# A change to a kernel

A Trainium2 kernel in Tile for eight cores. Each change is traced through the code before it is run; then its result is given, and at the end why.

## The inputs

From the reference program:

~~~python
D_MODEL = 1024
BATCH = 1
SEQ = 1024
DEPTH = 1
D_MIX = D_MODEL
D_A = D_MIX // 2
D_B = D_MIX - D_A
CHUNK = 128
H_A = 4
HD_A = D_A // H_A
H_B = 4
HD_B = D_B // H_B
CONV_W = 31
D_FF = 4 * D_MODEL
IN_COLS = 2 * D_A + 2 * D_B
EPS = 1e-6
DEPTH_2 = 2
N_A_LAYERS = DEPTH_2 // 2
N_B_LAYERS = DEPTH_2 - N_A_LAYERS
QB = 128
DA_HEAD_DIM = 64
DA_HEADS = D_MODEL // (2 * DA_HEAD_DIM)
DA_QK = DA_HEADS * 2 * DA_HEAD_DIM
DA_V = DA_HEADS * 2 * DA_HEAD_DIM
DA_IN = 2 * DA_QK + DA_V + DA_V
LAMBDA_INIT = tuple(0.8 - 0.6 * math.exp(-0.3 * l) for l in range(N_A_LAYERS))
SB_HEAD_DIM = 64
SB_HEADS = D_MODEL // SB_HEAD_DIM
SB_W = SB_HEADS * SB_HEAD_DIM
SB_IN = SB_W + SB_W
ROPE_THETA = 500000.0
ROT_DIM = DA_HEAD_DIM // 4
RMS_EPS = 1e-6
_drawn_inputs = setup_float32
def setup_float32(seed=0):
    out = dict(first_inputs(seed))
    for name, value in second_inputs(seed + 1).items():
        if name != "x":
            out[name + "_2"] = value
    return out
def setup_float32(seed=0):
    import zlib
    import numpy as np
    out = dict(_drawn_inputs(seed))
    spreads = {}
    factors = {'sgu_ln_g': 3.856,
     'sgu_ln_b': 8.0,
     'conv_ln_b': 4.939,
     'a_norm_2': 4.021,
     'a_q_norm_2': 8.0,
     'a_k_norm_2': 8.0,
     'a_lq1_2': 7.542,
     'a_lk1_2': 5.4,
     'a_lk2_2': 4.772,
     'a_subln_2': 6.245,
     'kv_norm_2': 7.005,
     'b_norm_2': 7.102}
    for name, (base, spread) in spreads.items():
        noise = np.random.default_rng([zlib.crc32(name.encode()), seed]).standard_normal(out[name].shape)
        drawn = base * np.exp(spread * noise) if base else spread * noise
        out[name] = __import__('jax').numpy.asarray(drawn.astype(out[name].dtype))
    for name, factor in factors.items():
        out[name] = (out[name] * factor).astype(out[name].dtype)
    return out
def setup_inputs():
    return {k: jnp.asarray(v).astype(jnp.bfloat16) for k, v in setup_float32(0).items()}
~~~

## The kernel

This version passes the check below.

~~~python
import math
import numpy as np
import concourse.bass as bass
import concourse.tile as tile
from concourse import mybir
from concourse.kernels.custom_comms.mesh import (
    tile_mesh_allgather_device,
    tile_mesh_alltoall_device,
)
F32 = mybir.dt.float32
BF = mybir.dt.bfloat16
FH = mybir.dt.float16
ACT = mybir.ActivationFunctionType
ALU = mybir.AluOpType
AX = mybir.AxisListType
P = 128
EPS = 1e-6
LAMBDA_INIT = 0.8 - 0.6 * math.exp(0.0)
GROUPS = [list(range(8))]
NEG = -1.0e30
def input_shard_spec():
    return {}
def kernel(tc: tile.TileContext, ins: dict, outs: list) -> None:
    nc = tc.nc
    out = outs[0]
    pid = nc.sync.partition_id()
    pos = np.arange(1024, dtype=np.float32)
    inv = np.power(np.float32(500000.0), -np.arange(8, dtype=np.float32) / np.float32(8))
    ang = pos[:, None] * inv[None, :].astype(np.float32)
    cs = np.concatenate([np.cos(ang), np.cos(ang), -np.sin(ang), np.sin(ang)], axis=1)
    cs = cs.reshape(8, 128, 32).transpose(1, 0, 2).reshape(128, 256).astype(np.float32)
    cs_t = nc.inline_tensor(np.ascontiguousarray(cs))
    halo_np = np.ones((8, 32), np.float32)
    halo_np[0] = 0.0
    halo_t = nc.inline_tensor(halo_np)
    eye_t = nc.inline_tensor(np.eye(128, dtype=np.float32))
    ii = np.arange(128)
    masks_np = np.concatenate(
        [
            np.where(ii[None, :] <= ii[:, None], 0.0, NEG),
            np.where(ii[:, None] > ii[None, :], -1.0, 0.0),
            np.where(ii[:, None] <= ii[None, :], -1.0, 0.0),
            np.where(ii[None, :] > ii[:, None], 0.0, NEG),
            np.where(ii[:, None] <= ii[None, :], 1.0, 0.0),
        ],
        axis=1,
    ).astype(np.float32)
    masks_t = nc.inline_tensor(masks_np)
    from contextlib import ExitStack
    with ExitStack() as ctx:
        const = ctx.enter_context(tc.sbuf_pool(name="const", bufs=1))
        wp = ctx.enter_context(tc.sbuf_pool(name="wp", bufs=10))
        keep = ctx.enter_context(tc.sbuf_pool(name="keep", bufs=1))
        xb = keep.tile([P, 1024], BF, name="xb")
        nc.sync.dma_start(out=xb[:], in_=ins["x"][0, bass.ds(pid * 128, 128), :])
        xh = keep.tile([32, 1024], BF, name="xh")
        nc.sync.dma_start(out=xh[:], in_=ins["x"][0, bass.ds((pid * 128 + 992) % 1024, 32), :])
        hmask = const.tile([32, 1], F32, name="hmask")
        nc.sync.dma_start(
            out=hmask[:], in_=halo_t[bass.ds(pid, 1), :].rearrange("a p -> p a")
        )
        eye = const.tile([P, P], F32, name="eye")
        nc.scalar.dma_start(out=eye[:], in_=eye_t[:, :])
        cw = const.tile([31, 512], BF, name="cw")
        nc.scalar.dma_start(out=cw[:], in_=ins["conv_w"][0])
        def bcast(name, src, n):
            t = const.tile([P, n], BF, name=name)
            nc.sync.dma_start(out=t[:], in_=src.partition_broadcast(P))
            return t
        def wcols(src, c0, n=512, eng=None):
            t = wp.tile([P, 8, n], BF, name="w")
            (eng or nc.sync).dma_start(
                out=t[:], in_=src[:, c0 : c0 + n].rearrange("(k p) c -> p k c", p=P)
            )
            return t
        g1 = bcast("g1", ins["norm1_g"][0], 1024)
        w_in = ins["w_in"][0]
        w_gate = wcols(w_in, 1536)
        w_val = wcols(w_in, 1024)
        rowc = const.tile([1, 1024], BF, name="rowc")
        nc.sync.dma_start(out=rowc[:, 0:512], in_=ins["conv_b"][0:1, :])
        nc.sync.dma_start(out=rowc[:, 512:1024], in_=ins["sgu_b"][0:1].rearrange("o h t -> o (h t)"))
        vec = const.tile([8, P], BF, name="vec")
        nc.sync.dma_start(out=vec[0:4, :], in_=ins["conv_ln_g"][0].rearrange("(a b) -> a b", b=P))
        nc.sync.dma_start(out=vec[4:8, :], in_=ins["conv_ln_b"][0].rearrange("(a b) -> a b", b=P))
        w_v = wcols(w_in, 512)
        sg = bcast("sg", ins["sgu_ln_g"][0], 512)
        sb = bcast("sb", ins["sgu_ln_b"][0], 512)
        sw = const.tile([P, 4, P], BF, name="sw")
        nc.sync.dma_start(out=sw[:], in_=ins["sgu_w"][0].rearrange("h t s -> t h s"))
        masks = const.tile([P, 5 * P], F32, name="masks")
        nc.sync.dma_start(out=masks[:], in_=masks_t[:, :])
        w_u = wcols(w_in, 0)
        w_o = [wcols(ins["w_out"][0], 512 * i) for i in range(2)]
        g2 = bcast("g2", ins["norm2_g"][0], 1024)
        eyeb = const.tile([P, P], BF, name="eyeb")
        nc.vector.tensor_copy(eyeb[:], eye[:])
        eyeh = const.tile([P, P], FH, name="eyeh")
        nc.vector.tensor_copy(eyeh[:], eye[:])
        ones = const.tile([1, P], BF, name="ones")
        nc.vector.memset(ones[:], 1.0)
        mhalf = const.tile([P, 64], F32, name="mhalf")
        nc.vector.memset(mhalf[:], -0.5)
        st = ctx.enter_context(tc.sbuf_pool(name="st", bufs=4))
        def rsqrt(dst, src, scale, n, parts=P):
            t = st.tile([P, n], F32, name="rs_t", tag=f"rs{n}")
            nc.vector.tensor_scalar(t[:parts], src, scale, EPS, op0=ALU.mult, op1=ALU.add)
            nc.gpsimd.tensor_tensor(out=dst, in0=t[:parts], in1=mhalf[:parts, 0:n], op=ALU.pow)
        def rms_rstd(src, scratch, n, parts=P, name="rr"):
            ss = st.tile([P, 1], F32, name="ss", tag="ss")
            nc.scalar.activation(scratch, src, ACT.Square, accum_out=ss[:parts])
            r = st.tile([P, 1], F32, name="rstd", tag="rstd")
            rsqrt(r[:parts], ss[:parts], 1.0 / n, 1, parts)
            return r
        def warm(pool, tag, bufs, lhsT, rhs, n):
            t = pool.tile([P, 512], F32, name="warm", tag=tag, bufs=bufs)
            for i in range(n):
                nc.tensor.matmul(t[:, 0 : rhs.free_size()], lhsT, rhs, start=(i == 0), stop=(i == n - 1), skip_group_check=True)
        def gather2(dst, src):
            with tc.collective(replica_groups=GROUPS, shared_outs=list(dst), sems=2) as cc:
                incs = [
                    cc.remote_dma_broadcast_einops(o, i, remote_sem=sem, repeat="R p f -> S p R f")
                    for o, i, sem in zip(dst, src, cc.sems)
                ]
                for o, sem, inc in zip(dst, cc.sems, incs):
                    cc.wait_inc(sem, inc, acquire=[o])
        with ExitStack() as pa:
            wk = pa.enter_context(tc.sbuf_pool(name="wkA", bufs=1))
            ps = pa.enter_context(tc.psum_pool(name="psA", bufs=1))
            mixh = wk.tile([P, 8, P], BF, name="mixh")
            mixl = wk.tile([P, 8, P], BF, name="mixl")
            mh2 = mixh[:].rearrange("p a b -> p (a b)")
            ml2 = mixl[:].rearrange("p a b -> p (a b)")
            pcw = ps.tile([P, 4, 32], BF, name="pcw", tag="tp", bufs=2)
            for h in range(4):
                nc.tensor.transpose(pcw[:, h, 0:31], cw[:, h * P : (h + 1) * P], eyeb[0:31, 0:31])
            cwT = const.tile([P, 4, 32], F32, name="cwT")
            nc.scalar.activation(cwT[:, :, 0:31], pcw[:, :, 0:31], ACT.Copy, scale=0.5)
            warm(ps, "tp", 2, eyeb[:], xb[:, 0:512], 18)
            junk = wk.tile([P, 1024], BF, name="junk")
            r1 = rms_rstd(xb[:], junk[:], 1024)
            rh = rms_rstd(xh[:], junk[0:32, :], 1024, parts=32)
            nc.vector.tensor_tensor(rh[0:32], rh[0:32], hmask[:], op=ALU.mult)
            h1 = wk.tile([P, 1024], F32, name="h1", tag="t1024", bufs=2)
            for q in range(2):
                sl = slice(512 * q, 512 * q + 512)
                nc.vector.scalar_tensor_tensor(h1[:, sl], xb[:, sl], r1[:], g1[:, sl], op0=ALU.mult, op1=ALU.mult)
            hh = wk.tile([32, 1024], F32, name="hh", tag="t1024", bufs=2)
            nc.vector.scalar_tensor_tensor(hh[:], xh[:], rh[0:32], g1[0:32, :], op0=ALU.mult, op1=ALU.mult)
            hTh = wk.tile([P, 8, 160], BF, name="hTh")
            hTl = wk.tile([P, 8, 160], BF, name="hTl")
            for q in range(2):
                pt = ps.tile([P, 4, P], F32, name="pt", tag="tp", bufs=2)
                for k in range(4):
                    nc.tensor.transpose(pt[:, k, :], h1[:, (4 * q + k) * P : (4 * q + k + 1) * P], eye[:])
                sl = slice(4 * q, 4 * q + 4)
                nc.scalar.copy(hTh[:, sl, 32:160], pt[:])
                nc.vector.tensor_tensor(hTl[:, sl, 32:160], pt[:], hTh[:, sl, 32:160], op=ALU.subtract)
            pth = ps.tile([P, 8, 32], F32, name="pth", tag="tp", bufs=2)
            for k in range(8):
                nc.tensor.transpose(pth[:, k, :], hh[:, k * P : (k + 1) * P], eye[0:32, 0:32])
            nc.scalar.copy(hTh[:, :, 0:32], pth[:])
            nc.vector.tensor_tensor(hTl[:, :, 0:32], pth[:], hTh[:, :, 0:32], op=ALU.subtract)
            diag = wk.tile([P, 4, 31, P], FH, name="diag")
            for h in range(4):
                for k in range(31):
                    if k % 8 == 7:
                        nc.gpsimd.tensor_scalar(diag[:, h, k, :], eyeh[:], cwT[:, h, k : k + 1], None, op0=ALU.mult)
                    elif k % 3 == 1:
                        nc.scalar.activation(diag[:, h, k, :], eyeh[:], ACT.Copy, scale=cwT[:, h, k : k + 1])
                    else:
                        nc.vector.tensor_scalar(diag[:, h, k, :], eyeh[:], cwT[:, h, k : k + 1], None, op0=ALU.mult)
            gT = wk.tile([P, 4, 160], FH, name="gT")
            for q in range(2):
                pva = ps.tile([P, 2, 160], F32, name="pva", tag="mm", bufs=4)
                pga = ps.tile([P, 2, 160], F32, name="pga", tag="mm", bufs=4)
                for dst, w in ((pga, w_gate), (pva, w_val)):
                    for j in range(2):
                        c = (2 * q + j) * P
                        for k in range(8):
                            nc.tensor.matmul(dst[:, j, :], w[:, k, c : c + P], hTh[:, k, :], start=(k == 0), stop=False)
                            nc.tensor.matmul(dst[:, j, :], w[:, k, c : c + P], hTl[:, k, :], start=False, stop=(k == 7))
                tg = wk.tile([P, 2, 160], F32, name="tg", bufs=2)
                nc.scalar.activation(tg[:], pga[:], ACT.Tanh, scale=0.5)
                nc.vector.scalar_tensor_tensor(
                    gT[:, 2 * q : 2 * q + 2, :], tg[:], 1.0, pva[:], op0=ALU.add, op1=ALU.mult
                )
            pvc = ps.tile([P, 8], BF, name="pvc", tag="tp", bufs=2)
            nc.tensor.transpose(pvc[:], vec[:], eyeb[0:8, 0:8])
            vecT = const.tile([P, 8], F32, name="vecT")
            nc.scalar.activation(vecT[:], pvc[:], ACT.Copy, scale=0.5)
            pc = ps.tile([P, 512], F32, name="pc", tag="mm", bufs=4)
            nc.tensor.matmul(pc[:], ones[:], rowc[:, 0:512], start=True, stop=False, skip_group_check=True)
            for h in range(4):
                for k in range(31):
                    nc.tensor.matmul(
                        pc[:, h * P : (h + 1) * P], gT[:, h, k + 2 : k + 130], diag[:, h, k, :],
                        start=False, stop=(k == 30), skip_group_check=True,
                    )
            cst = st.tile([P, 4, 6], F32, name="cst")
            cmv = st.tile([P, 4, 2], F32, name="cmv")
            for h in range(4):
                nc.vector.bn_stats(cst[:, h, :], pc[:, h * P : (h + 1) * P])
                nc.vector.bn_aggr(cmv[:, h, :], cst[:, h, :])
            cr = st.tile([P, 4], F32, name="cr")
            rsqrt(cr[:], cmv[:, :, 1], 1.0, 4)
            zc = wk.tile([P, 512], F32, name="zc", tag="t512", bufs=4)
            for h in range(4):
                sl = slice(h * P, (h + 1) * P)
                nc.vector.tensor_scalar(zc[:, sl], pc[:, sl], cmv[:, h, 0:1], cr[:, h : h + 1], op0=ALU.subtract, op1=ALU.mult)
            pzt = ps.tile([P, 4, P], F32, name="pzt", tag="tp", bufs=2)
            yb = wk.tile([P, 512], F32, name="yb", tag="t512", bufs=4)
            for h in range(4):
                nc.tensor.transpose(pzt[:, h, :], zc[:, h * P : (h + 1) * P], eye[:])
            for h in range(4):
                nc.vector.tensor_scalar(
                    yb[:, h * P : (h + 1) * P], pzt[:, h, :], vecT[:, h : h + 1], vecT[:, 4 + h : 5 + h],
                    op0=ALU.mult, op1=ALU.add,
                )
            tb = wk.tile([P, 512], F32, name="tb", tag="t512", bufs=4)
            nc.scalar.activation(tb[:], yb[:], ACT.Tanh)
            ob = wk.tile([P, 512], F32, name="ob", tag="t512", bufs=4)
            nc.vector.scalar_tensor_tensor(ob[:], tb[:], 1.0, yb[:], op0=ALU.add, op1=ALU.mult)
            nc.scalar.copy(mh2[:, 512:1024], ob[:])
            nc.vector.tensor_tensor(ml2[:, 512:1024], ob[:], mh2[:, 512:1024], op=ALU.subtract)
            ptw = ps.tile([P, 512], BF, name="ptw", tag="tp", bufs=2)
            wT = const.tile([P, 4, P], BF, name="wT")
            for h in range(4):
                nc.tensor.transpose(ptw[:, h * P : (h + 1) * P], sw[:, h, :], eyeb[:])
            for h in range(4):
                nc.vector.tensor_tensor(
                    wT[:, h, :], ptw[:, h * P : (h + 1) * P], masks[:, 4 * P : 5 * P], op=ALU.mult
                )
            maskb = const.tile([P, 4 * P], BF, name="maskb")
            nc.gpsimd.tensor_copy(maskb[:], masks[:, 0 : 4 * P])
            pv = ps.tile([P, 512], F32, name="pv", tag="mm", bufs=4)
            for k in range(8):
                nc.tensor.matmul(pv[:], hTh[:, k, 32:160], w_v[:, k, :], start=(k == 0), stop=False)
                nc.tensor.matmul(pv[:], hTl[:, k, 32:160], w_v[:, k, :], start=False, stop=(k == 7))
            vg = wk.tile([P, 512], F32, name="vg", tag="t512", bufs=4)
            nc.scalar.activation(vg[:], pv[:], ACT.Gelu)
            vst = st.tile([P, 6], F32, name="vst")
            nc.vector.bn_stats(vst[:], vg[:])
            vmv = st.tile([P, 2], F32, name="vmv")
            nc.vector.bn_aggr(vmv[:], vst[:])
            vr = st.tile([P, 1], F32, name="vr")
            rsqrt(vr[:], vmv[:, 1:2], 1.0, 1)
            vn = wk.tile([P, 512], F32, name="vn", tag="t512", bufs=4)
            nc.vector.tensor_scalar(vn[:], vg[:], vmv[:, 0:1], vr[:], op0=ALU.subtract, op1=ALU.mult)
            nc.vector.tensor_tensor(vn[:], vn[:], sg[:], op=ALU.mult)
            nc.vector.tensor_tensor(vn[:], vn[:], sb[:], op=ALU.add)
            vh = wk.tile([P, 512], BF, name="vh")
            vl = wk.tile([P, 512], BF, name="vl")
            nc.scalar.copy(vh[:], vn[:])
            nc.vector.tensor_tensor(vl[:], vn[:], vh[:], op=ALU.subtract)
            pu = ps.tile([P, 4, P], F32, name="pu", tag="mm", bufs=4)
            for j in range(4):
                for k in range(8):
                    nc.tensor.matmul(pu[:, j, :], w_u[:, k, j * P : (j + 1) * P], hTh[:, k, 32:160], start=(k == 0), stop=False)
                    nc.tensor.matmul(pu[:, j, :], w_u[:, k, j * P : (j + 1) * P], hTl[:, k, 32:160], start=False, stop=(k == 7))
            uT = wk.tile([P, 512], F32, name="uT")
            nc.scalar.activation(uT[:], pu[:].rearrange("p a b -> p (a b)"), ACT.Gelu)
            pm = ps.tile([P, 512], F32, name="pm", tag="mm", bufs=4)
            nc.tensor.matmul(pm[:], ones[:], rowc[:, 512:1024], start=True, stop=False, skip_group_check=True)
            for h in range(4):
                sl = slice(h * P, (h + 1) * P)
                nc.tensor.matmul(pm[:, sl], vh[:, sl], wT[:, h, :], start=False, stop=False, skip_group_check=True)
                nc.tensor.matmul(pm[:, sl], vl[:, sl], wT[:, h, :], start=False, stop=True, skip_group_check=True)
            av = wk.tile([P, 512], F32, name="av", tag="t512", bufs=4)
            nc.vector.tensor_tensor(av[:], uT[:], pm[:], op=ALU.mult)
            nc.scalar.copy(mh2[:, 0:512], av[:])
            nc.vector.tensor_tensor(ml2[:, 0:512], av[:], mh2[:, 0:512], op=ALU.subtract)
            x1 = keep.tile([P, 1024], F32, name="x1")
            for n in range(2):
                py = ps.tile([P, 512], F32, name="py", tag="y", bufs=2)
                for k in (4, 5, 6, 7, 0, 1, 2, 3):
                    nc.tensor.matmul(py[:], mixh[:, k, :], w_o[n][:, k, :], start=(k == 4), stop=False)
                    nc.tensor.matmul(py[:], mixl[:, k, :], w_o[n][:, k, :], start=False, stop=(k == 3))
                nc.vector.tensor_tensor(x1[:, n * 512 : (n + 1) * 512], py[:], xb[:, n * 512 : (n + 1) * 512], op=ALU.add)
            s2 = st.tile([P, 2], F32, name="s2")
            for q in range(2):
                sl = slice(512 * q, 512 * q + 512)
                nc.scalar.activation(junk[:, sl], x1[:, sl], ACT.Square, accum_out=s2[:, q : q + 1])
            warm(ps, "tp", 2, eyeb[:], junk[:, 512:1024], 4)
            s2s = st.tile([P, 1], F32, name="s2s")
            nc.vector.tensor_tensor(s2s[:], s2[:, 0:1], s2[:, 1:2], op=ALU.add)
            r2 = st.tile([P, 1], F32, name="r2")
            rsqrt(r2[:], s2s[:], 1.0 / 1024, 1)
            h2 = wk.tile([P, 1024], FH, name="h2")
            h2T = wk.tile([P, 8, P], FH, name="h2T")
            for q in range(2):
                sl = slice(512 * q, 512 * q + 512)
                nc.vector.scalar_tensor_tensor(h2[:, sl], x1[:, sl], r2[:], g2[:, sl], op0=ALU.mult, op1=ALU.mult)
                pt2 = ps.tile([P, 4, P], FH, name="pt2", tag="tp", bufs=2)
                for k in range(4):
                    nc.tensor.transpose(pt2[:, k, :], h2[:, (4 * q + k) * P : (4 * q + k + 1) * P], eyeh[:])
                if q:
                    nc.vector.tensor_copy(h2T[:, 4 * q : 4 * q + 4, :], pt2[:])
                else:
                    nc.scalar.copy(h2T[:, 4 * q : 4 * q + 4, :], pt2[:])
            py0 = ps.tile([P, 512], F32, name="py0", tag="y", bufs=2)
            py1 = ps.tile([P, 512], F32, name="py1", tag="y", bufs=2)
            fT = [None] * 8
            wf2 = [None] * 8
            def ff1(c):
                w1 = wcols(ins["w_ff1"][0], 512 * c)
                w2 = wp.tile([P, 4, 1024], BF, name="w")
                nc.sync.dma_start(
                    out=w2[:], in_=ins["w_ff2"][0][512 * c : 512 * c + 512, :].rearrange("(f p) d -> p f d", p=P)
                )
                wf2[c] = w2
                pf = ps.tile([P, 4, P], F32, name="pf", tag="mm", bufs=4)
                for j in range(4):
                    for k in range(8):
                        nc.tensor.matmul(pf[:, j, :], w1[:, k, j * P : (j + 1) * P], h2T[:, k, :], start=(k == 0), stop=(k == 7))
                rl = wk.tile([P, 512], F32, name="rl", tag="t512", bufs=4)
                pf2 = pf[:].rearrange("p a b -> p (a b)")
                nc.scalar.activation(rl[:], pf2, ACT.Relu, scale=0.125)
                t = wk.tile([P, 4, P], FH, name="fT", bufs=3)
                nc.vector.tensor_tensor(t[:].rearrange("p a b -> p (a b)"), rl[:], rl[:], op=ALU.mult)
                fT[c] = t
            def ff2(c):
                for j, n in [(j, n) for j in range(4) for n in range(2)] if c < 7 else [(j, n) for n in range(2) for j in range(4)]:
                    nc.tensor.matmul(
                        (py0, py1)[n][:], fT[c][:, j, :], wf2[c][:, j, n * 512 : (n + 1) * 512],
                        start=(c == 0 and j == 0), stop=(c == 7 and j == 3),
                    )
            cst_cs = const.tile([P, 8, 32], F32, name="cst_cs")
            qkg_b = const.tile([P, 2, 64], BF, name="qkg_b")
            lamv = const.tile([P, 4, 64], BF, name="lamv")
            gains2 = const.tile([16, P], BF, name="gains2")
            late = [
                (cst_cs[:].rearrange("p a b -> p (a b)"), cs_t[:, :]),
                (qkg_b[:, 0, :], ins["a_q_norm_2"][0].partition_broadcast(P)),
                (qkg_b[:, 1, :], ins["a_k_norm_2"][0].partition_broadcast(P)),
            ] + [
                (lamv[:, j, :], ins[nm][0].partition_broadcast(P))
                for j, nm in enumerate(("a_lq1_2", "a_lk1_2", "a_lq2_2", "a_lk2_2"))
            ] + [
                (gains2[0:8, :], ins["kv_norm_2"][:].rearrange("(a b) -> a b", b=P)),
                (gains2[8:16, :], ins["b_norm_2"][0].rearrange("(a b) -> a b", b=P)),
            ]
            ff1(0)
            for c in range(1, 8):
                ff1(c)
                ff2(c - 1)
                for dst_, src_ in late[2 * c - 2 : 2 * c]:
                    nc.sync.dma_start(out=dst_, in_=src_)
                if c == 6:
                    subg = bcast("subg", ins["a_subln_2"][0], 128)
                if c == 5:
                    gf = bcast("gf", ins["final_g"][:], 1024)
                    ga = bcast("ga", ins["a_norm_2"][0], 1024)
            lp = const.tile([P, 2, 64], F32, name="lp")
            lsum = const.tile([P, 2], F32, name="lsum")
            for j in range(2):
                nc.vector.tensor_tensor(lp[:, j, :], lamv[:, 2 * j, :], lamv[:, 2 * j + 1, :], op=ALU.mult)
            nc.vector.tensor_reduce(lsum[:], lp[:], axis=AX.X, op=ALU.add)
            lexp = const.tile([P, 2], F32, name="lexp")
            nc.scalar.activation(lexp[:], lsum[:], ACT.Exp)
            nlam = const.tile([P, 1], F32, name="nlam")
            nc.vector.tensor_tensor(nlam[:], lexp[:, 1:2], lexp[:, 0:1], op=ALU.subtract)
            nc.vector.tensor_scalar(nlam[:], nlam[:], -LAMBDA_INIT, None, op0=ALU.add)
            mneg = const.tile([P, 1], F32, name="mneg")
            nc.vector.tensor_reduce(mneg[:], lsum[:], axis=AX.X, op=ALU.max)
            nc.vector.tensor_scalar(mneg[:], mneg[:], 0.0, -1.0, op0=ALU.max, op1=ALU.mult)
            nc.vector.tensor_scalar(qkg_b[:, 0, :], qkg_b[:, 0, :], 0.125, None, op0=ALU.mult)
            subh = const.tile([P, P], F32, name="subh")
            nc.vector.tensor_scalar(subh[:], subg[:], 0.5 * (1.0 - LAMBDA_INIT), None, op0=ALU.mult)
            ff2(7)
            aw = wp.tile([P, 8, 512], BF, name="w")
            for j in range(4):
                nc.sync.dma_start(
                    out=aw[:, :, j * P : (j + 1) * P],
                    in_=ins["a_w_in_2"][0][:, bass.ds(pid * 128 + j * 1024, 128)].rearrange("(k p) c -> p k c", p=P),
                )
            x2 = wk.tile([P, 1024], F32, name="x2", tag="t1024", bufs=2)
            x3 = keep.tile([P, 1024], F32, name="x3")
            ha = wk.tile([P, 1024], F32, name="ha", tag="t1024", bufs=2)
            s4 = st.tile([P, 2, 2], F32, name="s4")
            for n, py in ((0, py0), (1, py1)):
                sl = slice(n * 512, (n + 1) * 512)
                nc.vector.scalar_tensor_tensor(x2[:, sl], py[:], 64.0, x1[:, sl], op0=ALU.mult, op1=ALU.add)
                nc.scalar.activation(junk[:, sl], x2[:, sl], ACT.Square, accum_out=s4[:, 0, n : n + 1])
                nc.vector.tensor_tensor(x3[:, sl], x2[:, sl], gf[:, sl], op=ALU.mult)
                nc.scalar.activation(junk[:, sl], x3[:, sl], ACT.Square, accum_out=s4[:, 1, n : n + 1])
            for n in range(2):
                sl = slice(n * 512, (n + 1) * 512)
                nc.vector.tensor_tensor(ha[:, sl], x3[:, sl], ga[:, sl], op=ALU.mult)
            s42 = st.tile([P, 2], F32, name="s42")
            nc.vector.tensor_reduce(s42[:], s4[:], axis=AX.X, op=ALU.add)
            m2 = st.tile([P, 2], F32, name="m2")
            nc.vector.tensor_scalar(m2[:, 0:1], s42[:, 0:1], 1.0 / 1024, EPS, op0=ALU.mult, op1=ALU.add)
            em = st.tile([P, 1], F32, name="em")
            nc.vector.tensor_scalar(em[:], m2[:, 0:1], EPS, None, op0=ALU.mult)
            nc.vector.scalar_tensor_tensor(m2[:, 1:2], s42[:, 1:2], 1.0 / 1024, em[:], op0=ALU.mult, op1=ALU.add)
            rr = st.tile([P, 2], F32, name="rr")
            nc.gpsimd.tensor_tensor(out=rr[:], in0=m2[:], in1=mhalf[:, 0:2], op=ALU.pow)
            haT = [keep.tile([P, 8, P], FH, name=f"haT{a}") for a in range(2)]
            for q in range(2):
                sl = slice(q * 512, (q + 1) * 512)
                nc.vector.tensor_scalar(ha[:, sl], ha[:, sl], rr[:, 1:2], None, op0=ALU.mult)
                pt = ps.tile([P, 4, P], F32, name="pt", tag="tp", bufs=2)
                for k in range(4):
                    nc.tensor.transpose(pt[:, k, :], ha[:, (4 * q + k) * P : (4 * q + k + 1) * P], eye[:])
                sl = slice(4 * q, 4 * q + 4)
                nc.scalar.copy(haT[0][:, sl, :], pt[:])
                nc.vector.tensor_tensor(haT[1][:, sl, :], pt[:], haT[0][:, sl, :], op=ALU.subtract)
            nc.scalar.activation(x3[:], x3[:], ACT.Copy, scale=rr[:, 0:1])
            warm(ps, "tp", 2, eyeh[:], haT[1][:, 4:8, :].rearrange("p k c -> p (k c)"), 22)
        x4 = keep.tile([P, 1024], F32, name="x4")
        with ExitStack() as pb:
            wk = pb.enter_context(tc.sbuf_pool(name="wkB", bufs=1))
            ps = pb.enter_context(tc.psum_pool(name="psB", bufs=1))
            hall = [wk.tile([P, 8, 8, P], FH, name=f"hall{a}") for a in range(2)]
            gather2(
                [hall[a][:].rearrange("p r k c -> p r (k c)") for a in range(2)],
                [haT[a][:].rearrange("p k c -> p (k c)") for a in range(2)],
            )
            qkT = [wp.tile([P, 4, 6, P], BF, name="w") for _ in range(2)]
            pks, ons = {}, {}
            vv = wk.tile([P, 8, P], FH, name="vv")
            oT = wk.tile([P, 8, P], FH, name="oT")
            first_mm = []
            sgls, ats = {}, {}
            pps = {}
            def stage_hi(i):
                if i % 2 == 0:
                    t = ps.tile([P, 2, 512], F32, name="pp", tag="s", bufs=3)
                    pps[i], pps[i + 1], pps[i, 1] = t[:, 0, :], t[:, 1, :], t
                for k in range(8):
                    mm = nc.tensor.matmul(pps[i], hall[0][:, i, k, :], aw[:, k, :], start=(k == 0), stop=False, skip_group_check=True)
                    if not first_mm:
                        first_mm.append(mm)
            def stage_lo(i):
                pp = pps[i]
                for k in range(8):
                    nc.tensor.matmul(pp[:, 0:256], hall[1][:, i, k, :], aw[:, k, 0:256], start=False, stop=(k == 7), skip_group_check=True)
            def stage_n(i):
                pq = wk.tile([P, 2, 512], F32, name="pq", bufs=2)
                nc.scalar.copy(pq[:], pps[i, 1][:])
                sq = wk.tile([P, 2, 4, 64], F32, name="sq", bufs=1)
                nc.scalar.activation(sq[:].rearrange("p r a b -> p r (a b)"), pq[:, :, 0:256], ACT.Square)
                qn = wk.tile([P, 2, 4, 64], F32, name="qn", bufs=2)
                pqv = pq[:, :, 0:256].rearrange("p r (t c b) -> p r t c b", c=2, b=64)
                ssq = st.tile([P, 2, 4], F32, name="ssq")
                rq = st.tile([P, 2, 4], F32, name="rq")
                for b in range(2):
                    nc.vector.tensor_tensor(
                        qn[:, b].rearrange("p (t c) b -> p t c b", c=2), pqv[:, b],
                        qkg_b[:].unsqueeze(2).to_broadcast([P, 2, 2, 64]), op=ALU.mult)
                    if b == 0:
                        nc.vector.tensor_reduce(ssq[:], sq[:], axis=AX.X, op=ALU.add)
                        rsqrt(rq[:].rearrange("p a b -> p (a b)"), ssq[:].rearrange("p a b -> p (a b)"), 1.0 / 64, 8)
                rt = wk.tile([P, 2, 4, 32], F32, name="rt", bufs=1)
                def csb(c0, n):
                    return cst_cs[:, i : i + 2, c0 : c0 + n].unsqueeze(2).to_broadcast([P, 2, 4, n])
                nc.vector.tensor_tensor(out=rt[:, :, :, 0:16], in0=qn[:, :, :, 0:16], in1=csb(0, 16), op=ALU.mult)
                nc.vector.tensor_tensor(out=rt[:, :, :, 16:24], in0=qn[:, :, :, 8:16], in1=csb(16, 8), op=ALU.mult)
                nc.vector.tensor_tensor(out=rt[:, :, :, 24:32], in0=qn[:, :, :, 0:8], in1=csb(24, 8), op=ALU.mult)
                nc.vector.tensor_tensor(out=qn[:, :, :, 0:16], in0=rt[:, :, :, 0:16], in1=rt[:, :, :, 16:32], op=ALU.add)
                for b in range(2):
                    nc.vector.tensor_tensor(qn[:, b], qn[:, b], rq[:, b, :].unsqueeze(2).to_broadcast([P, 4, 64]), op=ALU.mult)
                pk = wk.tile([P, 2, 6, 2, 64], BF, name="pk", bufs=2)
                nc.scalar.copy(pk[:, :, 0:2, 0, :], qn[:, :, 0:2, :])
                nc.vector.tensor_tensor(pk[:, :, 0:2, 1, :], qn[:, :, 0:2, :], pk[:, :, 0:2, 0, :], op=ALU.subtract)
                for b in range(2):
                    kd = qn[:, b, 2:4, :].unsqueeze(2).to_broadcast([P, 2, 2, 64])
                    nc.scalar.copy(pk[:, b, 2:4, :, :], kd)
                    nc.vector.tensor_tensor(pk[:, b, 4:6, :, :], kd, pk[:, b, 2:4, :, :], op=ALU.subtract)
                nc.scalar.copy(vv[:, i : i + 2, :], pq[:, :, 256:384])
                tg = wk.tile([P, 2, P], F32, name="tgB", bufs=1)
                nc.scalar.activation(tg[:], pq[:, :, 384:512], ACT.Tanh, scale=0.5)
                sgl = wk.tile([P, 2, P], F32, name="sgl", bufs=4)
                nc.gpsimd.tensor_tensor(
                    out=sgl[:], in0=pq[:, :, 384:512], in1=subh[:].unsqueeze(1).to_broadcast([P, 2, P]), op=ALU.mult)
                nc.vector.scalar_tensor_tensor(sgl[:], tg[:], 1.0, sgl[:], op0=ALU.add, op1=ALU.mult)
                for b in range(2):
                    sgls[i + b] = sgl[:, b, :]
                    pks[i + b] = pk[:, b]
            def stage_t(i):
                ptq = ps.tile([P, 6, P], BF, name="ptq", tag="po" if i % 2 else "tp", bufs=1)
                for a in range(6):
                    nc.tensor.transpose(ptq[:, a, :], pks[i][:, a].rearrange("p a b -> p (a b)"), eyeb[:])
                nc.scalar.copy(qkT[i // 4][:, i % 4], ptq[:])
            def stage_b(i):
                n = (i + 1) * P
                pr = []
                ls = st.tile([P, 2], F32, name="ls")
                both = ps.tile([P, 2, 512], F32, name="s", tag="s", bufs=3) if i < 4 else None
                mx = st.tile([P, 2], F32, name="mx")
                sv = []
                for c in range(2):
                    sv.append(both[:, c, :] if i < 4 else ps.tile([P, 1024], F32, name="s", tag="s", bufs=3))
                    s = sv[c]
                    for b0 in range(0, n, 512):
                        b1 = min(n, b0 + 512)
                        last = b1 == n
                        nc.tensor.matmul(s[:, b0:b1], qkT[i // 4][:, i % 4, c, :], qkT[b0 // 512][:, 0 : (b1 - b0) // P, 2 + c, :], start=True, stop=False, skip_group_check=True)
                        nc.tensor.matmul(s[:, b0:b1], qkT[i // 4][:, i % 4, c, :], qkT[b0 // 512][:, 0 : (b1 - b0) // P, 4 + c, :], start=False, stop=not last, skip_group_check=True)
                        if last:
                            nc.tensor.matmul(s[:, n - P : n], eyeb[:], maskb[:, 0:P], start=False, stop=True, skip_group_check=True)
                    if i >= 4:
                        nc.vector.tensor_reduce(mx[:, c : c + 1], s[:, 0:n], axis=AX.X, op=ALU.max, negate=True)
                if i < 4:
                    nc.vector.tensor_reduce(mx[:], both[:, :, 0:n], axis=AX.X, op=ALU.max, negate=True)
                mx0 = st.tile([P, 1], F32, name="mx0")
                nc.vector.tensor_tensor(mx0[:], mx[:, 0:1], mneg[:], op=ALU.add)
                for c in range(2):
                    pe = wk.tile([P, 1024], FH, name="pe", bufs=4)
                    nc.scalar.activation(pe[:, 0:n], sv[c][:, 0:n], ACT.Exp, bias=mx0[:] if c == 0 else mx[:, 1:2], accum_out=ls[:, c : c + 1])
                    pr.append(pe)
                lr = st.tile([P, 2], F32, name="lr")
                nc.vector.reciprocal(lr[:, 0:1], ls[:, 1:2])
                nc.vector.scalar_tensor_tensor(lr[:, 0:1], lr[:, 0:1], ls[:, 0:1], nlam[:], op0=ALU.mult, op1=ALU.mult)
                le = st.tile([P, 1], F32, name="le", bufs=6)
                nc.vector.scalar_tensor_tensor(le[:], ls[:, 0:1], EPS, ls[:, 0:1], op0=ALU.mult, op1=ALU.mult)
                at = pr[1]
                for b0 in range(0, n, 512):
                    b1 = min(n, b0 + 512)
                    nc.vector.scalar_tensor_tensor(at[:, b0:b1], pr[1][:, b0:b1], lr[:, 0:1], pr[0][:, b0:b1], op0=ALU.mult, op1=ALU.add)
                ats[i] = (at, le)
            def stage_c(i):
                at, le = ats[i]
                pta = ps.tile([P, 8, P], FH, name="pta", tag="tp", bufs=1)
                aT = wk.tile([P, 8, P], FH, name="aT", bufs=2)
                po = ps.tile([P, P], F32, name="po", tag="po", bufs=1)
                for j0 in range(0, i + 1, 4):
                    j1 = min(i + 1, j0 + 4)
                    for j in range(j0, j1):
                        nc.tensor.transpose(pta[:, j, :], at[:, j * P : (j + 1) * P], eyeh[:])
                    if j0 or i % 2 == 0:
                        nc.scalar.copy(aT[:, j0:j1, :], pta[:, j0:j1, :])
                    else:
                        nc.vector.tensor_copy(aT[:, j0:j1, :], pta[:, j0:j1, :])
                for j in range(i + 1):
                    nc.tensor.matmul(po[:], aT[:, j, :], vv[:, j, :], start=(j == 0), stop=(j == i))
                if i == 7:
                    warm(ps, "tp", 1, eyeh[:], aT[:, 4:8, :].rearrange("p k c -> p (k c)"), 4)
                so = wk.tile([P, P], FH, name="so", bufs=2)
                sso = st.tile([P, 1], F32, name="sso")
                nc.scalar.activation(so[:], po[:], ACT.Square, accum_out=sso[:])
                nc.vector.scalar_tensor_tensor(sso[:], sso[:], 1.0 / P, le[:], op0=ALU.mult, op1=ALU.add)
                ros = st.tile([P, 1], F32, name="ros")
                nc.gpsimd.tensor_tensor(out=ros[:], in0=sso[:], in1=mhalf[:, 0:1], op=ALU.pow)
                on = wk.tile([P, P], FH, name="on", bufs=2)
                nc.vector.scalar_tensor_tensor(on[:], po[:], ros[:], sgls[i], op0=ALU.mult, op1=ALU.mult)
                return on
            def stage_d(i, on):
                pot = ps.tile([P, P], FH, name="pot", tag="po", bufs=1)
                nc.tensor.transpose(pot[:], on[:], eyeh[:])
                nc.scalar.copy(oT[:, i, :], pot[:])
                if i == 7:
                    warm(ps, "tp", 1, eyeh[:], oT[:, 4:8, :].rearrange("p k c -> p (k c)"), 4)
            for i in range(3):
                stage_hi(i)
            stage_lo(0)
            stage_lo(1)
            stage_n(0)
            stage_lo(2)
            stage_hi(3)
            stage_lo(3)
            stage_n(2)
            stage_hi(4)
            stage_lo(4)
            stage_t(0)
            stage_t(1)
            stage_hi(5)
            stage_lo(5)
            stage_n(4)
            stage_b(0)
            stage_hi(6)
            stage_lo(6)
            stage_t(2)
            stage_t(3)
            stage_b(1)
            ons[0] = stage_c(0)
            stage_hi(7)
            stage_lo(7)
            stage_n(6)
            stage_b(2)
            ons[1] = stage_c(1)
            stage_d(0, ons[0])
            stage_t(4)
            stage_t(5)
            stage_b(3)
            stage_d(1, ons[1])
            ons[2] = stage_c(2)
            stage_b(4)
            stage_d(2, ons[2])
            ons[3] = stage_c(3)
            stage_t(6)
            stage_t(7)
            stage_b(5)
            stage_d(3, ons[3])
            ons[4] = stage_c(4)
            for i in (5, 6, 7):
                if i < 7:
                    stage_b(i + 1)
                stage_d(i - 1, ons[i - 1])
                ons[i] = stage_c(i)
            stage_d(7, ons[7])
            def after(dma):
                tc.add_manual_dep(
                    dma.ins, first_mm[0].ins.name,
                    mybir.DependencyInfo(mybir.DependencyClass.Sync, mybir.DependencyReason.DATA),
                )
            w_ao, w_bo = [], []
            for lst, src in ((w_ao, "a_w_out_2"), (w_bo, "b_w_out_2")):
                for nn in range(2):
                    t = wp.tile([P, 8, 512], BF, name="w")
                    after(nc.sync.dma_start(
                        out=t[:], in_=ins[src][0][:, nn * 512 : nn * 512 + 512].rearrange("(k p) c -> p k c", p=P)))
                    lst.append(t)
            kvw = wp.tile([P, 8, 512], BF, name="w")
            for j in range(2):
                after(nc.sync.dma_start(
                    out=kvw[:, :, j * P : (j + 1) * P],
                    in_=ins["w_kv_2"][:, bass.ds(pid * 128 + j * 1024, 128)].rearrange("(k p) c -> p k c", p=P),
                ))
                after(nc.sync.dma_start(
                    out=kvw[:, :, (2 + j) * P : (3 + j) * P],
                    in_=ins["b_w_in_2"][0][:, bass.ds(pid * 128 + j * 1024, 128)].rearrange("(k p) c -> p k c", p=P),
                ))
            pg = ps.tile([P, 16], BF, name="pg", tag="po", bufs=1)
            nc.tensor.transpose(pg[:], gains2[:], eyeb[0:16, 0:16])
            gT2 = const.tile([P, 16], F32, name="gT2")
            nc.scalar.copy(gT2[:], pg[:])
            kvh = wp.tile([P, 8, 512], FH, name="w")
            for k in range(8):
                nc.vector.tensor_scalar(kvh[:, k, 0:256], kvw[:, k, 0:256], gT2[:, k : k + 1], None, op0=ALU.mult)
                nc.vector.tensor_scalar(kvh[:, k, 256:512], kvw[:, k, 256:512], gT2[:, 8 + k : 9 + k], None, op0=ALU.mult)
            oall = wk.tile([P, 8, P], FH, name="oall")
            tile_mesh_alltoall_device(tc, oall[:], oT[:], replica_groups=GROUPS)
            junk = hall[0][:, 0, :, :].rearrange("p k c -> p (k c)")
            s5 = st.tile([P, 2], F32, name="s5")
            for nn in range(2):
                py = ps.tile([P, 512], F32, name="pyB", tag="s", bufs=3)
                for k in range(8):
                    nc.tensor.matmul(py[:], oall[:, k, :], w_ao[nn][:, k, :], start=(k == 0), stop=(k == 7))
                sl = slice(nn * 512, (nn + 1) * 512)
                nc.vector.tensor_tensor(x4[:, sl], py[:], x3[:, sl], op=ALU.add)
                nc.scalar.activation(junk[:, sl], x4[:, sl], ACT.Square, accum_out=s5[:, nn : nn + 1])
            s5s = st.tile([P, 1], F32, name="s5s")
            nc.vector.tensor_tensor(s5s[:], s5[:, 0:1], s5[:, 1:2], op=ALU.add)
            rb = st.tile([P, 1], F32, name="rb")
            rsqrt(rb[:], s5s[:], 1.0 / 1024, 1)
            hb = wk.tile([P, 1024], FH, name="hb", tag="oall")
            hbT = [keep.tile([P, 4, P], FH, name=f"hbT{q}") for q in range(2)]
            for q in range(2):
                sl = slice(q * 512, (q + 1) * 512)
                nc.vector.tensor_scalar(hb[:, sl], x4[:, sl], rb[:], None, op0=ALU.mult)
                pt2 = ps.tile([P, 4, P], FH, name="pt2b", tag="tp" if q else "po", bufs=1)
                for k in range(4):
                    nc.tensor.transpose(pt2[:, k, :], hb[:, (4 * q + k) * P : (4 * q + k + 1) * P], eyeh[:])
                nc.scalar.copy(hbT[q][:], pt2[:])
            warm(ps, "s", 3, eyeh[:], hbT[1][:].rearrange("p k c -> p (k c)"), 8)
        with ExitStack() as pcx:
            wk = pcx.enter_context(tc.sbuf_pool(name="wkC", bufs=1))
            ps = pcx.enter_context(tc.psum_pool(name="psC", bufs=1))
            hall = [wp.tile([P, 8, 4, P], FH, name="w") for q in range(2)]
            gather2(
                [hall[q][:].rearrange("p r k c -> p r (k c)") for q in range(2)],
                [hbT[q][:].rearrange("p k c -> p (k c)") for q in range(2)],
            )
            kT = wk.tile([P, 1024], FH, name="kT")
            qz = wk.tile([P, 2, 1024], FH, name="qz")
            nc.vector.memset(qz[:], 0.0)
            vz = wk.tile([P, 8, 2, P], FH, name="vz")
            nc.vector.memset(vz[:], 0.0)
            sgT = wk.tile([P, 1024], FH, name="sgT")
            act_order = tc.manual_schedule(engines={mybir.EngineType.Activation})
            act_order.__enter__()
            pjs = {}
            def part(key, q):
                c0, c = key
                if q == 0:
                    pjs[key] = ps.tile([P, 512], F32, name="pj", tag="pz", bufs=8)
                for k in range(4):
                    nc.tensor.matmul(
                        pjs[key][:], kvh[:, 4 * q + k, c0 : c0 + P], hall[q][:, 4 * c : 4 * c + 4, k, :],
                        start=(q == 0 and k == 0), stop=(q == 1 and k == 3),
                    )
            L = {}
            def zunit(c, j, h):
                qs, qe = max(c * 512, j * P), (c + 1) * 512
                n = qe - qs
                pz = ps.tile([P, 512], F32, name="pz", tag="pz", bufs=8)
                nc.tensor.matmul(
                    pz[:, 0:n], kT[:, j * P : (j + 1) * P], qz[:, h, qs:qe], start=True, stop=(j < 4 * c), skip_group_check=True
                )
                if j >= 4 * c:
                    nc.tensor.matmul(pz[:, 0:P], eyeb[:], maskb[:, 3 * P : 4 * P], start=False, stop=True, skip_group_check=True)
                lt = wk.tile([P, n], BF, name=f"L{c}{j}{h}")
                bt = wk.tile([P, n], BF, name=f"B{c}{j}{h}")
                t = wk.tile([P, 512], F32, name="spl", bufs=4)
                nc.scalar.activation(t[:, 0:n], pz[:, 0:n], ACT.Softplus)
                nc.vector.tensor_tensor(bt[:], pz[:, 0:n], t[:, 0:n], op=ALU.subtract)
                nc.gpsimd.tensor_copy(lt[:], t[:, 0:n])
                L[c, j, h] = (lt, bt)
            for key in ((0, 0), (256, 0), (0, 1), (256, 1)):
                part(key, 0)
            for key in ((0, 0), (256, 0), (0, 1), (256, 1)):
                part(key, 1)
            s0, s1 = slice(0, 512), slice(512, 1024)
            nc.scalar.copy(kT[:, s0], pjs[0, 0][:])
            nc.scalar.activation(qz[0:64, 0, s0], pjs[256, 0][0:64, :], ACT.Copy, scale=0.125)
            nc.vector.tensor_scalar(qz[64:128, 1, s0], pjs[256, 0][64:128, :], 0.125, None, op0=ALU.mult)
            nc.vector.tensor_scalar(qz[0:64, 0, s1], pjs[256, 1][0:64, :], 0.125, None, op0=ALU.mult)
            nc.vector.tensor_scalar(qz[64:128, 1, s1], pjs[256, 1][64:128, :], 0.125, None, op0=ALU.mult)
            units = [(0, j, h) for j in range(3, -1, -1) for h in range(2)] + [(1, j, h) for j in range(7, -1, -1) for h in range(2)]
            fill = [("v", j) for j in range(8)] + [("g", c) for c in range(2)]
            vflat = vz[:].rearrange("p j h (e c) -> p j (h e) c", e=2)
            for n_, u in enumerate(units):
                zunit(*u)
                if n_ == 1:
                    nc.scalar.copy(kT[:, s1], pjs[0, 1][:])
                if n_ % 2 == 1 and fill:
                    kind, j = fill.pop(0)
                    if kind == "v":
                        pvv = ps.tile([P, 2, 64], F32, name="pvv", tag="pz", bufs=8)
                        for k in range(8):
                            nc.tensor.matmul(
                                pvv[:].rearrange("p a b -> p (a b)"), hall[k // 4][:, j, k % 4, :], kvh[:, k, 128:256],
                                start=(k == 0), stop=(k == 7))
                        nc.scalar.copy(vflat[:, j, 0:4:3, :], pvv[:])
                    else:
                        part((384, j), 0)
                        part((384, j), 1)
            def gate(c):
                tg = wk.tile([P, 512], F32, name="tgC", bufs=1)
                pj = pjs[384, c]
                nc.scalar.activation(tg[:], pj[:], ACT.Tanh, scale=0.5)
                nc.vector.scalar_tensor_tensor(
                    sgT[:, c * 512 : (c + 1) * 512], tg[:], 1.0, pj[:], op0=ALU.add, op1=ALU.mult)
            oTb = wk.tile([P, 8, P], FH, name="oTb")
            fb = {(c, h): ps.tile([P, 512], F32, name=f"fb{c}{h}", tag="pz", bufs=8) for c in (1, 0) for h in range(2)}
            pos = {c: ps.tile([P, 512], F32, name=f"poC{c}", tag="pz", bufs=8) for c in (1, 0)}
            started = set()
            def eunit(c, j, h):
                qs, qe = max(c * 512, j * P), (c + 1) * 512
                n = qe - qs
                cs_ = slice(qs - c * 512, 512)
                f, (lt, bt) = fb[c, h], L[c, j, h]
                nc.tensor.matmul(f[:, cs_], maskb[:, P : 2 * P], lt[:], start=(j == 4 * c + 3), stop=True, skip_group_check=True)
                d = wk.tile([P, 512], F32, name="dC", bufs=3)
                nc.vector.tensor_tensor(d[:, 0:n], f[:, cs_], bt[:], op=ALU.add)
                a = wk.tile([P, 512], FH, name="aTC", bufs=4)
                nc.scalar.activation(a[:, 0:n], d[:, 0:n], ACT.Exp)
                if j > 0:
                    nc.tensor.matmul(f[:, cs_], maskb[:, 2 * P : 3 * P], lt[:], start=False, stop=True, skip_group_check=True)
                def av():
                    nc.tensor.matmul(
                        pos[c][:, cs_], vz[:, j, h, :], a[:, 0:n], start=(c not in started), stop=(j == 0 and h == 1), skip_group_check=True
                    )
                    started.add(c)
                return av
            def finish(c):
                nc.vector.scalar_tensor_tensor(
                    oTb[:, 4 * c : 4 * c + 4, :].rearrange("p a b -> p (a b)"), pos[c][:], 0.5, sgT[:, c * 512 : (c + 1) * 512],
                    op0=ALU.mult, op1=ALU.mult,
                )
            seq = []
            for t in range(8):
                seq += [(1, 7 - t, h) for h in range(2)]
                if 1 <= t <= 4:
                    seq += [(0, 4 - t, h) for h in range(2)]
            pend = []
            for n_, (c, j, h) in enumerate(seq):
                if n_ in (2, 6):
                    gate(n_ // 4)
                pend.append((eunit(c, j, h), c, j, h))
                if len(pend) > 3:
                    av, c_, j_, h_ = pend.pop(0)
                    av()
                    if (c_, j_, h_) == (0, 0, 1):
                        finish(0)
            for av, c_, j_, h_ in pend:
                av()
            finish(1)
            act_order.__exit__(None, None, None)
            oall = wk.tile([P, 8, P], FH, name="oallb")
            tile_mesh_alltoall_device(tc, oall[:], oTb[:], replica_groups=GROUPS)
            warm(ps, "pz", 8, eyeh[:], oTb[:, 4:8, :].rearrange("p k c -> p (k c)"), 8)
            xo = [wk.tile([P, 512], BF, name=f"xo{nn}") for nn in range(2)]
            fin = [wp.tile([P, 8, 512], BF, name="w") for nn in range(2)]
            for nn in range(2):
                py = ps.tile([P, 512], F32, name="pyC", tag="pz", bufs=8)
                for k in range(8):
                    nc.tensor.matmul(py[:], oall[:, k, :], w_bo[nn][:, k, :], start=(k == 0), stop=(k == 7))
                sl = slice(nn * 512, (nn + 1) * 512)
                nc.vector.tensor_tensor(xo[nn][:], py[:], x4[:, sl], op=ALU.add)
            gather2([f[:] for f in fin], [x[:] for x in xo])
            for nn in range(2):
                sl = slice(nn * 512, (nn + 1) * 512)
                nc.sync.dma_start(out=out[0][:, sl].rearrange("(r p) d -> p r d", p=P), in_=fin[nn][:])
~~~

## The check

Each version is built for the chip and then run in the instruction-level simulator with its race detector on. The run must end, and the outputs must be finite and agree with the reference within bounds. A version can fail by a data race, a semaphore race, a deadlock, NaN or inf, wrong values, a read of memory that it has not written, or a refusal by the build. The simulator fills memory that was never written with NaN and refuses most reads of bytes that still belong to an earlier tile. Tile gives a tile its slot at its first write; tiles of one tag take their slots in the order in which the code first writes them, while other ready work may be reordered; a deadlock over slots is found when the kernel is built.

## Change 1, to the kernel above

~~~diff
--- before.py
+++ after.py
@@ -3,6 +3,11 @@
 import concourse.bass as bass
 import concourse.tile as tile
 from concourse import mybir
+from concourse.libnrt import (
+    PhysicalAddress,
+    get_dma_mask_from_physical,
+    logical_to_physical_core_id,
+)
 from concourse.kernels.custom_comms.mesh import (
     tile_mesh_allgather_device,
     tile_mesh_alltoall_device,
@@ -790,7 +795,25 @@
                     nc.tensor.matmul(py[:], oall[:, k, :], w_bo[nn][:, k, :], start=(k == 0), stop=(k == 7))
                 sl = slice(nn * 512, (nn + 1) * 512)
                 nc.vector.tensor_tensor(xo[nn][:], py[:], x4[:, sl], op=ALU.add)
-            gather2([f[:] for f in fin], [x[:] for x in xo])
-            for nn in range(2):
-                sl = slice(nn * 512, (nn + 1) * 512)
-                nc.sync.dma_start(out=out[0][:, sl].rearrange("(r p) d -> p r d", p=P), in_=fin[nn][:])
+            with tc.collective(replica_groups=GROUPS, shared_outs=[f[:] for f in fin], sems=2) as cc:
+                for arm in tc.SwitchCoreId([mybir.EngineType.Pool], n=512):
+                    rank = arm.logical % 8
+                    base = arm.logical - rank
+                    phys = [
+                        logical_to_physical_core_id(base + r, arm.node_id_4, trn_type="TRN2") for r in range(8)
+                    ]
+                    assert phys[rank] == arm.pa.phys
+                    root = PhysicalAddress.from_phys(phys[0])
+                    masks_to = [get_dma_mask_from_physical(p_, phys[0]) for p_ in phys]
+                    for nn in range(2):
+                        cc.remote_dma(
+                            fin[nn][:, rank, :], xo[nn][:], remote_sem=cc.sems[nn],
+                            pid=root.pnc, routing_id=root.rid, dma_engine_mask=masks_to[rank],
+                        )
+                    if rank == 0:
+                        for nn in range(2):
+                            cc.wait_inc(cc.sems[nn], sum(bin(m).count("1") for m in masks_to), acquire=[fin[nn][:]])
+            with tc.If(pid == 0):
+                for nn in range(2):
+                    sl = slice(nn * 512, (nn + 1) * 512)
+                    nc.sync.dma_start(out=out[0][:, sl].rearrange("(r p) d -> p r d", p=P), in_=fin[nn][:])
~~~

### Trace

1. Hunks in order.
- Hunk 1 imports `PhysicalAddress`, `get_dma_mask_from_physical` and `logical_to_physical_core_id`. No buffer is touched.
- Hunk 2 removes the last `gather2` (`fin` from `xo`, two semaphores, einops broadcast, waits on every core). It adds a `tc.collective` with `sems=2`, a `SwitchCoreId` over Pool with `n=512`, two `cc.remote_dma` per arm into `fin[nn][:, rank, :]` on core `phys[0]`, and `cc.wait_inc` only where `rank == 0`.
- The same hunk puts the two output DMAs under `tc.If(pid == 0)`. Pools, tags and tile shapes stay as they were: `fin` is `[128, 8, 512]` BF in tag "w", `xo` is `[128, 512]` BF.

2. Shapes and indices. `fin[nn][:, rank, :]` is `[128, 512]`, 1024 bytes per partition at offset 1024·rank. `xo[nn][:]` is `[128, 512]` BF. Rank 0 fills bytes 0..1023, rank 3 bytes 3072..4095, rank 7 bytes 7168..8191 of the 8192-byte row. Do two senders overlap in core 0's `fin`? No, the `rank` index separates them, and `nn` selects separate tiles. Both operands are SBUF, which a DMA may access.

3. Rank arithmetic. For `arm.logical = 0`: rank 0, base 0. For 5: rank 5, base 0. For 511: rank 7, base 504. `phys` lists eight cores starting at `base`, and `assert phys[rank] == arm.pa.phys` compares the arm's own entry at build time. `root` is `phys[0]` in every arm of one group, so all eight send to the same core. The helper's mapping is outside the printed lines, so the assert itself cannot be evaluated.

4. Semaphore count. Every rank r sends with `masks_to[r]`, and core 0 waits for `sum(bin(m).count("1") for m in masks_to)` on `cc.sems[nn]`. If mask r has m_r engines and each engine posts one increment, `sems[0]` on core 0 receives m_0 + ... + m_7, exactly the sum. The Trainium skill says each participating engine's last descriptor makes a strongly ordered +1 after that engine's data, while the sequencer or Pool may add an excess up to a larger requested increment. Which remote increment `cc.remote_dma` requests is not printed. Does one semaphore shared by eight senders make an ambiguous wait? An intermediate total would be ambiguous, but the wait is for the full total and nothing else on this semaphore is shown, so all increments must have arrived. `nn=0` and `nn=1` use different semaphores. The count closes under the one-per-engine reading, which matches the use of masks.

5. Cores 1..7 and the wait. Could such a core stand waiting for increments nobody sends? `if rank == 0:` guards `wait_inc`, and nothing is sent to cores 1..7 on these semaphores. Any readiness exchange belongs to the body of `tc.collective`, which all eight cores enter. No missing increment appears in the printed lines. On those cores `fin` receives no remote data and is never acquired.

6. Lifetime of `xo` and `x4`. Each `xo[nn]` is written by `nc.vector.tensor_tensor(xo[nn][:], py[:], x4[:, sl], op=ALU.add)` and read by the send. Is the read ordered behind the write? The source is a tile operand of a traced instruction in the arm, so the read-after-write is tracked, as for any tile. No later instruction rewrites `xo`. Closed.

7. Slots of `fin`. The tag "w" pool has ten slots of up to 8192 bytes. Both `fin` tiles were allocated before the change, at the same point, and are first written at the collective in both versions. On core 0 a remote write from a faster core must not reach a slot while core 0 still reads its earlier tile. `shared_outs=[f[:] for f in fin]` declares both tiles to the collective exactly for that, as the removed `gather2` did with `list(dst)`. The handshake's code is not printed. No shorter lifetime is introduced.

8. The read on core 0. `acquire=[fin[nn][:]]` follows the full-count wait in Pool's stream, and the output DMA on sync reads `fin[nn][:]` afterwards. The acquire gives the tile a producer on Pool, and the sync DMA depends on it. On core 0 all 8 KiB per partition have arrived before the read. Its `out` becomes complete: for nn=0 columns 0..511, for nn=1 columns 512..1023, rows r·128 + p for r 0..7.

9. The conditional. `pid = nc.sync.partition_id()` is a sync value, and both instructions inside `tc.If(pid == 0)` are sync DMAs. Is the condition needed by another engine? None of the enclosed instructions runs elsewhere, and a runtime comparison is the form the language gives for `tc.If`. How the builder lowers the comparison is not shown. No refusal follows from the printed lines.

10. `out` on the other cores. Before the change, every core ran `nc.sync.dma_start(out=out[0][:, sl]..., in_=fin[nn][:])` for both halves. All eight cores wrote all 1024 rows, after a broadcast that gave each the full result. Now core 3 evaluates `pid == 0` as false, skips both DMAs, and has no other write to `out`: the only lines naming `out` as a destination are these two. The same holds for cores 1, 2, 4, 5, 6 and 7.

11. Might `out` be one buffer that core 0 alone fills for all? In the passing version eight cores would then write the same DRAM bytes with nothing ordering them, which the race detector would meet. So `out` is a buffer per core, and seven are left never written. Memory never written holds NaN in the simulator. Whether the check inspects every core's output or core 0's alone is not printed. Its statement is that the outputs must be finite, without naming a core.

12. Weighing. Core 0's data path closes through the disjoint `rank` slices, the full-count wait and the acquire. The sharpest finding is step 10: seven cores never write `out` on any schedule, which shows as NaN if their outputs are compared. Lesser risks are the remote increment size of step 4 and the unseen helpers. The forecast is NaN in an output, with a substantial chance of passing if only the first core's output is read.

Verdict before the run: it produces NaN or inf (chance of passing: 42 in 100).

### Result

The version passed the check.

## Why change 1 passed

A near version read memory that it had not written, or went out of bounds:

~~~text
concourse.bass_interp.WorkerFailure: Worker process crashed during simulation: 2 (exit code 1), 3 (exit code 1), 5 (exit code 1), 6 (exit code 1), 7 (exit code 1), 8 (exit code 1)
Worker 2 raised RuntimeError: Attempt to read data for sbuf tensor w_2789 (id: 421) accessed memory that's potentially conflicting with
- w_1064 (line 76, id: 95)
- w_1381 (line 425, id: 134)
(The other workers' errors are in this exception's `raised`, and on stderr.)
~~~

From that version to this one:

~~~diff
--- before.py
+++ after.py
@@ -814,5 +814,6 @@
                         for nn in range(2):
                             cc.wait_inc(cc.sems[nn], sum(bin(m).count("1") for m in masks_to), acquire=[fin[nn][:]])
-            for nn in range(2):
-                sl = slice(nn * 512, (nn + 1) * 512)
-                nc.sync.dma_start(out=out[0][:, sl].rearrange("(r p) d -> p r d", p=P), in_=fin[nn][:])
+            with tc.If(pid == 0):
+                for nn in range(2):
+                    sl = slice(nn * 512, (nn + 1) * 512)
+                    nc.sync.dma_start(out=out[0][:, sl].rearrange("(r p) d -> p r d", p=P), in_=fin[nn][:])
~~~

The weakest place is the read of `fin` on cores 1 to 7. Every arm sends to `root`, built from `phys[0]`, so only core 0's `fin` tiles are filled. The old `gather2` filled them on every core.

The near version ran `nc.sync.dma_start(out=out[0][:, sl]..., in_=fin[nn][:])` unconditionally. Its message says `w_2789` was read over bytes conflicting with `w_1064` and `w_1381`. `fin` carries `name="w"` in the ten-slot pool `wp`, and the lines that differ read no other tile, so `w_2789` is a `fin` tile; the other two, also named `w`, are earlier holders of its bytes. The refusal rule comes from the check's text and this message.

`with tc.If(pid == 0):` around both stores is the whole difference, and removes that read on the seven other cores. On core 0, eight senders fill eight slices `fin[nn][:, rank, :]`, and each `cc.sems[nn]` is announced at the sum over `masks_to`. `cc.wait_inc` holds no engine; `acquire=[fin[nn][:]]` makes the later store wait. Only the arms with `rank == 0` (64 of the 512) announce a count, and the join pads the other arms up to it, so cores 1 to 7 wait for nothing unsent.

Seven cores no longer store `out`. The pass shows the check needs no store from them; the output convention is not printed.

On a chip. No chip run of this version is shown, and a pass in the simulator leaves that open.

The trace in hindsight. Steps 11 and 12 went wrong. The absence of stores was traced correctly: "seven cores never write `out` on any schedule". It was then assumed that `out` on those cores is compared. Step 11 admitted that this "is not printed", yet step 12 forecast NaN from it. Its dismissal of a single shared `out`, that the race detector would meet the eight writers, was also asserted without a line.

The printed code pointed elsewhere. Step 5 noted that on cores 1 to 7 `fin` "receives no remote data and is never acquired". The next question was who reads `fin` there. The answer is only the two stores, and `tc.If(pid == 0)` keeps them off those cores. That protection was not named.

Step 8 is false where it places a "full-count wait in Pool's stream" and makes Pool a producer: `cc.wait_inc` executes nothing, and the store itself waits for the count. Step 5 also missed that the arms whose `rank` is not 0 are padded at the join to the total that the `rank == 0` arms announce. The sums of step 4 stand.

To carry over. When a broadcast becomes a gather to one core, find every later read of the destination tile on the cores that no longer receive data, and check that a condition on the core excludes it or that the core itself has written that tile before. A skipped output store is a fault only if the check reads that core's output.
